# A change to a kernel

A Trainium2 kernel in raw Bass for eight cores. Each change is traced through the code before it is run; then its result is given, and at the end why.

## The reference

~~~python
import jax, jax.numpy as jnp
from jax import lax
import numpy as np
D_MODEL = 1024
BATCH = 32
SEQ = 2048
DEPTH = 2
HEAD_DIM = 64
N_Q_HEADS = 16
N_KV_HEADS = 4
GQA_GROUP = N_Q_HEADS // N_KV_HEADS
ATTN_WIDTH = N_Q_HEADS * HEAD_DIM
KV_WIDTH = N_KV_HEADS * HEAD_DIM
WINDOW = 128
BLOCK = WINDOW
CONV_WIDTH = D_MODEL
CONV_K = 3
D_FF = 4 * D_MODEL
RMS_EPS = 1e-6
NEG_INF = -1e30
IN_SPLIT_SIZES = (ATTN_WIDTH, KV_WIDTH, KV_WIDTH, CONV_WIDTH, CONV_WIDTH, CONV_WIDTH, D_MODEL, D_MODEL)
IN_COLS = sum(IN_SPLIT_SIZES)
kernel_name = "hybrid_swa_sink_alibi_shortconv_gated_block"
def rmsnorm(x, g):
    xf = x.astype(jnp.float32)
    y = xf * lax.rsqrt(jnp.mean(xf * xf, axis=-1, keepdims=True) + RMS_EPS)
    return (y * g.astype(jnp.float32)).astype(x.dtype)
def alibi_slopes():
    h = np.arange(1, N_Q_HEADS + 1, dtype=np.float32)
    return jnp.asarray(np.power(np.float32(2.0), -8.0 * h / N_Q_HEADS), dtype=jnp.float32)
def sliding_window_sink_attention(q, k, v, sinks):
    B, S = q.shape[0], q.shape[1]
    nblk = S // BLOCK
    qb = q.reshape(B, nblk, BLOCK, N_KV_HEADS, GQA_GROUP, HEAD_DIM)
    kb = k.reshape(B, nblk, BLOCK, N_KV_HEADS, HEAD_DIM)
    vb = v.reshape(B, nblk, BLOCK, N_KV_HEADS, HEAD_DIM)
    pad = ((0, 0), (1, 0), (0, 0), (0, 0), (0, 0))
    k_band = jnp.concatenate([jnp.pad(kb[:, :-1], pad), kb], axis=2)
    v_band = jnp.concatenate([jnp.pad(vb[:, :-1], pad), vb], axis=2)
    qb = jnp.moveaxis(qb, 1, 0)
    k_band = jnp.moveaxis(k_band, 1, 0)
    v_band = jnp.moveaxis(v_band, 1, 0)
    r = jnp.arange(BLOCK)[:, None]
    j = jnp.arange(2 * BLOCK)[None, :]
    dist = BLOCK + r - j
    in_window = (dist >= 0) & (dist < WINDOW)
    slopes = alibi_slopes().reshape(N_KV_HEADS, GQA_GROUP)
    bias = -slopes[:, :, None, None] * dist.astype(jnp.float32)[None, None]
    sink = sinks.astype(jnp.float32).reshape(1, N_KV_HEADS, GQA_GROUP, 1, 1)
    scale = HEAD_DIM ** -0.5
    def one_block(args):
        qi, ki, vi, i = args
        s = jnp.einsum('bqhgd,bkhd->bhgqk', qi, ki, preferred_element_type=jnp.float32) * scale + bias
        valid = in_window & ((i - 1) * BLOCK + j >= 0)
        s = jnp.where(valid, s, NEG_INF)
        m = jnp.maximum(jnp.max(s, axis=-1, keepdims=True), sink)
        p = jnp.exp(s - m)
        denom = jnp.sum(p, axis=-1, keepdims=True) + jnp.exp(sink - m)
        return jnp.einsum('bhgqk,bkhd->bqhgd', (p / denom).astype(vi.dtype), vi)
    out = lax.map(one_block, (qb, k_band, v_band, jnp.arange(nblk)))
    return jnp.moveaxis(out, 0, 1).reshape(B, S, ATTN_WIDTH)
def gated_short_conv(b_gate, c_gate, u, conv_w, conv_b):
    y = c_gate * u
    z = lax.conv_general_dilated(
        y, conv_w[:, None, :], window_strides=(1,), padding=[(CONV_K - 1, 0)],
        dimension_numbers=('NWC', 'WIO', 'NWC'), feature_group_count=CONV_WIDTH)
    return b_gate * (z + conv_b)
def setup_inputs(seed: int = 0) -> dict:
    key = jax.random.key(seed)
    ks = jax.random.split(key, 18)
    f32 = jnp.float32
    nrm = lambda k, shape, s: jax.random.normal(k, shape, f32) * s
    return {
        "x": nrm(ks[0], (BATCH, SEQ, D_MODEL), 1.0),
        "g_mix": 1.0 + nrm(ks[1], (DEPTH, D_MODEL), 0.02),
        "w_in": nrm(ks[2], (DEPTH, D_MODEL, IN_COLS), D_MODEL ** -0.5),
        "b_gates": nrm(ks[3], (DEPTH, 2 * D_MODEL), 0.02),
        "sinks": nrm(ks[4], (DEPTH, N_Q_HEADS), 1.0),
        "w_attn_out": nrm(ks[5], (DEPTH, ATTN_WIDTH, D_MODEL), ATTN_WIDTH ** -0.5),
        "conv_w": nrm(ks[6], (DEPTH, CONV_K, CONV_WIDTH), CONV_K ** -0.5),
        "conv_b": nrm(ks[7], (DEPTH, CONV_WIDTH), 0.02),
        "w_conv_out": nrm(ks[8], (DEPTH, CONV_WIDTH, D_MODEL), CONV_WIDTH ** -0.5),
        "w_o": nrm(ks[9], (DEPTH, D_MODEL, D_MODEL), D_MODEL ** -0.5),
        "g_mlp": 1.0 + nrm(ks[10], (DEPTH, D_MODEL), 0.02),
        "w_up": nrm(ks[11], (DEPTH, D_MODEL, D_FF), D_MODEL ** -0.5),
        "w_down": nrm(ks[12], (DEPTH, D_FF, D_MODEL), D_FF ** -0.5),
        "g_final": 1.0 + nrm(ks[13], (D_MODEL,), 0.02),
    }
def reference(x, g_mix, w_in, b_gates, sinks, w_attn_out, conv_w, conv_b, w_conv_out, w_o,
              g_mlp, w_up, w_down, g_final):
    B, S, _ = x.shape
    split_idx = list(np.cumsum(IN_SPLIT_SIZES)[:-1])
    for l in range(DEPTH):
        h = rmsnorm(x, g_mix[l])
        proj = jnp.einsum('bsd,dc->bsc', h, w_in[l])
        q, k, v, cb, cc, cu, ga, gc = jnp.split(proj, split_idx, axis=-1)
        q = q.reshape(B, S, N_Q_HEADS, HEAD_DIM)
        k = k.reshape(B, S, N_KV_HEADS, HEAD_DIM)
        v = v.reshape(B, S, N_KV_HEADS, HEAD_DIM)
        y_attn = jnp.einsum('bse,ed->bsd', sliding_window_sink_attention(q, k, v, sinks[l]), w_attn_out[l])
        y_conv = jnp.einsum('bse,ed->bsd', gated_short_conv(cb, cc, cu, conv_w[l], conv_b[l]), w_conv_out[l])
        gate_a = jax.nn.sigmoid(ga + b_gates[l, :D_MODEL])
        gate_c = jax.nn.sigmoid(gc + b_gates[l, D_MODEL:])
        merged = gate_a * y_attn + gate_c * y_conv
        x = x + jnp.einsum('bsd,de->bse', merged, w_o[l])
        h2 = rmsnorm(x, g_mlp[l])
        u = jnp.square(jax.nn.relu(jnp.einsum('bsd,df->bsf', h2, w_up[l])))
        x = x + jnp.einsum('bsf,fd->bsd', u, w_down[l])
    return rmsnorm(x, g_final)
~~~

## The kernel

This version passes the check below.

~~~python
import numpy as np
import ml_dtypes
import concourse.bass as bass
import concourse.mybir as mybir
from concourse.bass_utils import run_bass_kernel_spmd
F32 = mybir.dt.float32
BF16 = mybir.dt.bfloat16
AF = mybir.ActivationFunctionType
ALU = mybir.AluOpType
D = 1024
KC = 8
T = 512
NBLK = 4
L_FULL = 2
SEQ = 2048
N_CORES = 8
NQH = 16
HD = 64
EPS = 1e-6
NWSLOT = 5
NPSB = 8
SPASS = (1, 2, 0, 1, 2)
XP = 4
WP = 4
TDMA = 3
OQ, OK_, OV, OCB, OCC, OCU, OGA, OGC = 0, 1024, 1280, 1536, 2560, 3584, 4608, 5632
HE = [0, 1, 2, 3, 8, 9, 10, 11]
HO = [4, 5, 6, 7, 12, 13, 14, 15]
def _win_perm():
    cols = []
    for c in range(8):
        cols += list(range(OQ + HE[c] * 64, OQ + HE[c] * 64 + 64))
        cols += list(range(OQ + HO[c] * 64, OQ + HO[c] * 64 + 64))
    cols += list(range(OK_, OK_ + 256))
    cols += list(range(OV, OV + 256))
    for i in range(8):
        cols += list(range(OCC + 128 * i, OCC + 128 * i + 128))
        cols += list(range(OCU + 128 * i, OCU + 128 * i + 128))
        cols += list(range(OCB + 128 * i, OCB + 128 * i + 128))
        cols += list(range(OGC + 128 * i, OGC + 128 * i + 128))
    cols += list(range(OGA, OGA + 1024))
    return np.asarray(cols, dtype=np.int64)
MQ, MKV, MC, MGA = 0, 1024, 1536, 5632
def _tile_catalogue():
    t = [("win", 0, MQ, 512), ("win", 0, MQ + 512, 512), ("win", 0, MKV, 512)]
    t += [("win", 0, MC + 512 * i, 512) for i in range(8)]
    t += [("wco", 0, 512 * jg, 512) for jg in range(2)]
    for jg in range(2):
        t += [("win", 0, MGA + 512 * jg, 512), ("wao", 0, 512 * jg, 512)]
    t += [("wo", 0, 512 * og, 512) for og in range(2)]
    t += [("wup", 0, 512 * fg, 512) for fg in range(8)]
    t += [("wdn", 1024 * kq, 512 * og, 512) for og in range(2) for kq in range(4)]
    return t
T512 = _tile_catalogue()
TIDX = {k: i for i, k in enumerate(T512)}
class Prog:
    ENG = ["pe", "act", "dve", "pool", "sp"]
    def __init__(self):
        self.q = {e: [] for e in self.ENG}
        self.cnt = {}
        self.seen = {e: {} for e in self.ENG}
        self.lastw = {}
        self.readers = {}
    def op(self, eng, fn, reads=(), writes=(), inc=True, dma=None):
        deps = {}
        def add(t):
            if t is None:
                return
            s, v = t
            if v > deps.get(s, 0):
                deps[s] = v
        for r in reads:
            add(self.lastw.get(r))
        for w in writes:
            add(self.lastw.get(w))
            rd = self.readers.get(w)
            if rd:
                for s, v in rd.items():
                    add((s, v))
        waits = []
        seen = self.seen[eng]
        for s, v in deps.items():
            if s == "pe" and eng == "pe":
                continue
            if v > seen.get(s, 0):
                waits.append((s, v))
                seen[s] = v
        if dma is not None:
            self.cnt[dma] = self.cnt.get(dma, 0) + 16
            tok = (dma, self.cnt[dma])
            incspec = (dma, 16)
        elif inc:
            self.cnt[eng] = self.cnt.get(eng, 0) + 1
            tok = (eng, self.cnt[eng])
            incspec = (eng, 1)
        else:
            tok = (eng, self.cnt.get(eng, 0) + 1)
            incspec = None
        self.q[eng].append((waits, fn, incspec))
        for r in reads:
            rd = self.readers.setdefault(r, {})
            if tok[1] > rd.get(tok[0], 0):
                rd[tok[0]] = tok[1]
        for w in writes:
            self.lastw[w] = tok
            self.readers[w] = {}
        return tok
    def final_wait(self, eng, toks):
        waits = []
        for s, v in toks:
            if v > self.seen[eng].get(s, 0):
                waits.append((s, v))
                self.seen[eng][s] = v
        self.q[eng].append((waits, None, None))
    def sem_keys(self):
        return list(self.cnt.keys())
def build_program(ntiles, depth, tiles_per_seq=4, dbg=None):
    nc = bass.Bass("TRN2", target_bir_lowering=False)
    L = depth
    dt = nc.dram_tensor
    N512 = len(T512)
    x_d = dt("x", [ntiles, 128, KC * T], F32, kind="ExternalInput").ap()
    out_d = dt("out", [ntiles, 128, KC * T], F32, kind="ExternalOutput").ap()
    w512_d = dt("w512", [L, N512, 128, KC * 512], F32, kind="ExternalInput").ap()
    NPV = L * 64 + 8
    pvec_d = dt("pvec", [128, NPV], F32, kind="ExternalInput").ap()
    sink_d = dt("sinkb", [128, L * 16], F32, kind="ExternalInput").ap()
    etab_d = dt("etab", [128, 2 * 16 * 128], F32, kind="ExternalInput").ap()
    idb_d = dt("identb", [128, 128], BF16, kind="ExternalInput").ap()
    scr512 = dt("wscr512", [L, N512, 128, KC * 512], BF16, kind="Internal").ap()
    sb = nc.alloc_sbuf_tensor
    big = sb("big", [128, 32, T], BF16)
    xT = sb("xT", [128, 2, KC, T], F32)
    hb = sb("hb", [128, KC, T], BF16)
    mbuf = sb("mbuf", [128, KC, T], F32)
    kT = sb("kT", [128, L, 2, 5 * 128], BF16)
    Vt = sb("Vt", [128, L, 5, 4 * 65], BF16)
    etab = sb("etab_s", [128, 2, 16, 128], F32)
    PT = sb("PT", [128, 4, 1024], BF16)
    sexp = sb("sexp", [128, 4, T], F32)
    ccs = sb("ccs", [128, T], F32)
    yb = sb("yb", [128, 2, T + 2], F32)
    zb = sb("zb", [128, 2, T], F32)
    yh = sb("yh", [128, L, 8, 2], F32)
    attn_n = sb("attn_n", [128, 3, D], BF16)
    den = sb("den", [128, 2, 8], F32)
    rden = sb("rden", [128, 2, 8], F32)
    wk = sb("wk", [128, 5, T], F32)
    ssb = sb("ssb", [128, T], BF16)
    mse = sb("mse", [128, T], F32)
    rst = sb("rst", [128, 3, T], F32)
    wbuf = sb("wbuf", [128, NWSLOT, KC, 512], BF16)
    pvec = sb("pvec_s", [128, NPV], F32)
    hbias = sb("hbias", [128, L, 16], F32)
    sexpk = sb("sinkexp", [128, L * 16], F32)
    epsc = sb("epsc", [128, 1], F32)
    identb = sb("identb_s", [128, 128], BF16)
    ones = sb("ones", [128, 128], BF16)
    psf = nc.alloc_psum_tensor("psf", [128, NPSB, 512], F32)
    P = Prog()
    P.sbuf_left = nc.sbuf_bytes_remaining
    def col(name, l, c):
        base = {"g_mix": 0, "g_mlp": 8, "b_ga": 16, "b_gc": 24, "cw0": 32, "cw1": 40, "cw2": 48, "cb": 56}[name]
        o = l * 64 + base + c
        return pvec[:, o:o + 1]
    def gfin(c):
        o = L * 64 + c
        return pvec[:, o:o + 1]
    PV_, SK_, ET_, ID_, ON_, EP_, HBI_ = [("c", i) for i in range(7)]
    def emit_xload(t, pieces=XP, after=()):
        b = t % 2
        n = KC // pieces
        for p in range(pieces):
            P.op("sp", lambda e, t=t, b=b, p=p, n=n: e.dma_start(
                out=xT[:, b, p * n:(p + 1) * n, :].rearrange("q a n -> q (a n)"),
                in_=x_d[t, :, p * n * T:(p + 1) * n * T]),
                reads=after, writes=[("xT", b, p * n + i) for i in range(n)], dma=("xl", b, p))
    P.op("sp", lambda e: e.dma_start(out=pvec[:], in_=pvec_d), writes=[PV_], dma=("cst", 0))
    emit_xload(0, KC)
    X0 = [("xT", 0, KC - 1)]
    P.op("sp", lambda e: e.dma_start(out=sexpk[:], in_=sink_d), reads=X0, writes=[SK_], dma=("cst", 1))
    P.op("sp", lambda e: e.dma_start(out=identb[:], in_=idb_d), reads=X0, writes=[ID_], dma=("cst", 2))
    P.op("sp", lambda e: e.dma_start(out=etab[:].rearrange("p a h q -> p (a h q)"), in_=etab_d), reads=X0, writes=[ET_], dma=("cst", 3))
    P.q["sp"][-1][0].append((("w", 1), 16))
    P.op("dve", lambda e: e.memset(ones[:], 1.0), writes=[ON_])
    P.op("dve", lambda e: e.memset(epsc[:], EPS), writes=[EP_])
    P.op("dve", lambda e: e.memset(Vt[:], 1.0), writes=[("V", l, s) for l in range(L) for s in range(5)])
    for l in range(L):
        P.op("dve", lambda e, l=l: e.tensor_scalar(hbias[:, l, :], pvec[:, l * 64 + 16:l * 64 + 32], 0.5, None, ALU.mult),
             reads=[PV_], writes=[HBI_])
    wtiles = []
    sp_at = []
    cur = {"t": 0}
    def wget(kind, l, r0, c0, ncol):
        i = len(wtiles)
        slot = i % NWSLOT
        res = ("w", slot)
        rd = dict(P.readers.get(res, {}))
        wtiles.append(((kind, l, r0, c0, ncol), slot, rd, cur["t"]))
        fill = i // NWSLOT + 1
        P.lastw[res] = (res, 16 * fill)
        P.readers[res] = {}
        P.cnt[res] = 16 * fill
        if i == 0:
            for p in range(WP - 1):
                P.lastw[("wf", p)] = (("wf", p), 16)
                P.cnt[("wf", p)] = 16
        sp_at.append(len(P.q["sp"]))
        return slot
    def emit_weight_dmas():
        seen = P.seen["pool"]
        q = P.q["pool"]
        st_cnt = {}
        stored = {}
        stores = []
        def need(s, v, waits):
            if v > seen.get(s, 0):
                waits.append((s, v))
                seen[s] = v
        nth = {}
        for i, ((kind, l, r0, c0, ncol), slot, rd, t_) in enumerate(wtiles):
            idx = TIDX[(kind, r0, c0, ncol)]
            scr = scr512[l, idx]
            srcf = w512_d[l, idx]
            key = (l, idx)
            if key not in nth:
                nth[key] = len(nth)
            fill = i // NWSLOT + 1
            waits = []
            for s, v in rd.items():
                need(s, v, waits)
            if i in (1, 2):
                need(("xl", 0, KC // 2 * i - 1), 16, waits)
            if st_cnt.get(slot, 0):
                need(("ws", slot), st_cnt[slot], waits)
            dst = wbuf[:, slot, :, 0:ncol]
            if key in stored:
                need(stored[key][0], stored[key][1], waits)
                s_ = scr.rearrange("p (kc n) -> p kc n", kc=KC)
            else:
                s_ = srcf.rearrange("p (kc n) -> p kc n", kc=KC)
            np_ = WP if i == 0 else 1
            n_ = KC // np_
            for p in range(np_):
                q.append((waits if p == 0 else [], (lambda e, dst=dst, s_=s_, p=p, n_=n_: e.dma_start(
                    out=dst[:, p * n_:(p + 1) * n_, :], in_=s_[:, p * n_:(p + 1) * n_, :])),
                    (("w", slot) if p == np_ - 1 else ("wf", p), 16)))
            if key not in stored and t_ == (1 if nth[key] < 10 else SPASS[nth[key] % len(SPASS)]):
                st_cnt[slot] = st_cnt.get(slot, 0) + 16
                P.cnt[("ws", slot)] = st_cnt[slot]
                stored[key] = (("ws", slot), st_cnt[slot])
                d_ = scr.rearrange("p (kc n) -> p kc n", kc=KC)
                stores.append((sp_at[max(i - 1, 0)], ([(("w", slot), 16 * fill)], (lambda e, dst=dst, d_=d_: e.dma_start(
                    out=d_, in_=dst)), (("ws", slot), 16))))
        for at, item in reversed(stores):
            P.q["sp"].insert(at, item)
    psstate = {"n": 0, "ring": list(range(NPSB))}
    def psget():
        r = psstate["ring"]
        b = r[psstate["n"] % len(r)]
        psstate["n"] += 1
        return b
    rr = {}
    def ring(name, n):
        v = rr.get(name, 0)
        rr[name] = v + 1
        return v % n
    def mm(b, lhsT, rhs, start, stop, reads, inc):
        P.op("pe", lambda e: e.matmul(psf[:, b, :], lhsT, rhs, start=start, stop=stop),
             reads=reads, writes=[("ps", b)], inc=inc)
    def mm_group(b, slot, c0, src):
        for kc in range(KC):
            ap, res = src(kc)
            mm(b, wbuf[:, slot, kc, c0:c0 + 128], ap, kc == 0, kc == KC - 1, [("w", slot), res], kc == KC - 1)
    def mm_outer(bs, slot, src):
        for kc in range(KC):
            ap, res = src(kc)
            p = kc * WP // KC
            wres = ("wf", p) if len(wtiles) == 1 and p < WP - 1 else ("w", slot)
            for c, b in enumerate(bs):
                mm(b, wbuf[:, slot, kc, c * 128:(c + 1) * 128], ap, kc == 0, kc == KC - 1,
                   [wres, res], kc == KC - 1)
    def bigc(i):
        return big[:, i, :]
    H0, Q0, CV0, AT0 = 0, 8, 16, 24
    def s_hb(kc):
        return hb[:, kc, :], ("hb", kc)
    def s_h0(kc):
        return bigc(H0 + kc), ("big", H0 + kc)
    def s_cv(kc):
        return bigc(CV0 + kc), ("big", CV0 + kc)
    def s_at(kc):
        return bigc(AT0 + kc), ("big", AT0 + kc)
    def stat_chunk(xb, kc):
        acc = sexp[:, 0, :]
        if kc == 0:
            P.op("act", lambda e: e.activation(acc, xT[:, xb, kc, :], AF.Square),
                 reads=[("xT", xb, kc)], writes=[("sx", 0)])
            return
        s = 1 + ring("sq", 3)
        P.op("act", lambda e: e.activation(sexp[:, s, :], xT[:, xb, kc, :], AF.Square),
             reads=[("xT", xb, kc)], writes=[("sx", s)])
        if kc == KC - 1:
            P.op("dve", lambda e: e.tensor_tensor(ssb[:], acc, sexp[:, s, :], ALU.add),
                 reads=[("sx", 0), ("sx", s)], writes=[("ssb",)])
        else:
            P.op("dve", lambda e: e.tensor_tensor(acc, acc, sexp[:, s, :], ALU.add),
                 reads=[("sx", 0), ("sx", s)], writes=[("sx", 0)])
    def stat_mm():
        b = psget()
        mm(b, ones[:], ssb[:], True, True, [ON_, ("ssb",)], True)
        return b
    def stat_fin(b, r, power):
        P.op("act", lambda e: e.activation(mse[:], psf[:, b, :], AF.Ln, bias=epsc[:, 0:1], scale=1.0 / D),
             reads=[("ps", b), EP_], writes=[("mse",)])
        P.op("act", lambda e: e.activation(rst[:, r, :], mse[:], AF.Exp, scale=power),
             reads=[("mse",)], writes=[("rst", r)])
    R1, R2, RF = 0, 1, 2
    def norm_chunk(dst, dres, xb, kc, g, r):
        P.op("dve", lambda e: e.scalar_tensor_tensor(dst, xT[:, xb, kc, :], g, rst[:, r, :], ALU.mult, ALU.mult),
             reads=[("xT", xb, kc), ("rst", r), PV_], writes=[dres])
    def h_ahead(xb, kc):
        norm_chunk(hb[:, kc, :], ("hb", kc), xb, kc, col("g_mix", 0, kc), R1)
    def emit_final(t, pieces):
        xb = t % 2
        for kc in range(KC):
            norm_chunk(xT[:, xb, kc, :], ("xT", xb, kc), xb, kc, gfin(kc), RF)
            if (kc + 1) % (KC // pieces) == 0:
                n = KC // pieces
                k0 = kc + 1 - n
                P.op("sp", lambda e, k0=k0, n=n: e.dma_start(
                    out=out_d[t, :, k0 * T:(k0 + n) * T],
                    in_=xT[:, xb, k0:k0 + n, :].rearrange("q a n -> q (a n)")),
                    reads=[("xT", xb, k0 + i) for i in range(n)], dma=("xo", xb, kc))
    fin = []
    for kc in range(KC):
        P.op("dve", lambda e, kc=kc: e.tensor_scalar(hb[:, kc, :], xT[:, 0, kc, :], col("g_mix", 0, kc), None, ALU.mult),
             reads=[("xT", 0, kc), PV_], writes=[("hb", kc)])
        stat_chunk(0, kc)
    def emit_layer(t, l):
        xb = t % 2
        first = (t % tiles_per_seq == 0)
        last_of_seq = (t % tiles_per_seq == tiles_per_seq - 1)
        late = l > 0 or t == 0
        s_h = s_h0 if late else s_hb
        psstate["ring"] = list(range(NPSB))
        def q_evict(b, c):
            if not late:
                P.op("act", lambda e: e.activation(bigc(Q0 + c), psf[:, b, :], AF.Copy, scale=0.125),
                     reads=[("ps", b)], writes=[("big", Q0 + c)])
            else:
                P.op("dve", lambda e: e.scalar_tensor_tensor(bigc(Q0 + c), psf[:, b, :], 0.125, rst[:, R1, :], ALU.mult, ALU.mult),
                     reads=[("ps", b), ("rst", R1)], writes=[("big", Q0 + c)])
        def h_mix(kc):
            norm_chunk(bigc(H0 + kc), ("big", H0 + kc), xb, kc, col("g_mix", l, kc), R1)
        slot = wget("win", l, 0, MQ, 512)
        bs = [psget() for _ in range(4)]
        mm_outer(bs, slot, s_hb)
        if late:
            stat_fin(stat_mm(), R1, -0.5)
            h_mix(0)
            h_mix(1)
        for c in range(4):
            q_evict(bs[c], c)
        if late:
            for kc in range(2, KC):
                h_mix(kc)
        slot = wget("win", l, 0, MQ + 512, 512)
        for c in range(4):
            b = psget()
            mm_group(b, slot, c * 128, s_hb)
            if fin and c == 0:
                stat_fin(stat_mm(), RF, -0.5)
            q_evict(b, 4 + c)
        slot = wget("win", l, 0, MKV, 512)
        for cc_ in range(2):
            b = psget()
            mm_group(b, slot, cc_ * 128, s_hb)
            if late:
                P.op("dve", lambda e, b=b, cc_=cc_: e.tensor_tensor(kT[:, l, cc_, 128:640], psf[:, b, :], rst[:, R1, :], ALU.mult),
                     reads=[("ps", b), ("rst", R1)], writes=[("kT", l, 1 + s_) for s_ in range(4)])
            else:
                P.op("act", lambda e, b=b, cc_=cc_: e.activation(kT[:, l, cc_, 128:640], psf[:, b, :], AF.Copy),
                     reads=[("ps", b)], writes=[("kT", l, 1 + s_) for s_ in range(4)])
        for blk in range(NBLK):
            b = psget()
            for kc in range(KC):
                ap, res = s_h(kc)
                P.op("pe", lambda e, b=b, slot=slot, kc=kc, blk=blk, ap=ap: e.matmul(
                    psf[:, b, 0:256], ap[:, blk * 128:(blk + 1) * 128], wbuf[:, slot, kc, 256:512],
                    start=(kc == 0), stop=(kc == KC - 1)),
                    reads=[("w", slot), res], writes=[("ps", b)], inc=(kc == KC - 1))
            P.op("act", lambda e, b=b, blk=blk: e.activation(
                Vt[:, l, 1 + blk, :].rearrange("p (g d) -> p g d", g=4)[:, :, 0:64],
                psf[:, b, 0:256].rearrange("p (g d) -> p g d", g=4), AF.Copy),
                reads=[("ps", b)], writes=[("V", l, 1 + blk)])
        if fin:
            emit_final(fin.pop(0), XP)
        if t == 0 and l == 0:
            P.op("act", lambda e: e.activation(sexpk[:], sexpk[:], AF.Exp), reads=[SK_], writes=[SK_])
        emit_mix(t, l, s_h, first, last_of_seq)
        psstate["ring"] = list(range(NPSB))
        gq = []
        def ga(j, sg):
            bg = psget()
            mm_group(bg, sg, (j % 4) * 128, s_h)
            gs = ring("gate", 3)
            P.op("act", lambda e: e.activation(wk[:, gs, :], psf[:, bg, :], AF.Tanh, bias=hbias[:, l, j:j + 1], scale=0.5),
                 reads=[("ps", bg), HBI_], writes=[("wk", gs)])
            gq.append(gs)
        def ya(j, sw):
            by = psget()
            mm_group(by, sw, (j % 4) * 128, s_at)
            gs = gq.pop(0)
            ts = 3 + ring("tmpb", 2)
            P.op("dve", lambda e: e.scalar_tensor_tensor(wk[:, ts, :], wk[:, gs, :], 1.0, psf[:, by, :], ALU.add, ALU.mult),
                 reads=[("ps", by), ("wk", gs)], writes=[("wk", ts)])
            P.op("dve", lambda e: e.tensor_tensor(bigc(CV0 + j), wk[:, ts, :], mbuf[:, j, :], ALU.add),
                 reads=[("wk", ts), ("m", j)], writes=[("big", CV0 + j)])
        sgs, sws = {}, {}
        seq = [("g", 0), ("g", 1), ("g", 2)]
        for j in range(8):
            seq.append(("y", j))
            if j + 3 < 8:
                seq.append(("g", j + 3))
        for kind, j in seq:
            if kind == "g":
                if j // 4 not in sgs:
                    sgs[j // 4] = wget("win", l, 0, MGA + 512 * (j // 4), 512)
                ga(j, sgs[j // 4])
            else:
                if j // 4 not in sws:
                    sws[j // 4] = wget("wao", l, 0, 512 * (j // 4), 512)
                ya(j, sws[j // 4])
        def wo_evict(b, j):
            P.op("dve", lambda e: e.scalar_tensor_tensor(xT[:, xb, j, :], psf[:, b, :], 0.5, xT[:, xb, j, :], ALU.mult, ALU.add),
                 reads=[("ps", b), ("xT", xb, j)], writes=[("xT", xb, j)])
            P.op("act", lambda e: e.activation(hb[:, j, :], xT[:, xb, j, :], AF.Copy, scale=col("g_mlp", l, j)),
                 reads=[("xT", xb, j), PV_], writes=[("hb", j)])
        slot = wget("wo", l, 0, 0, 512)
        bs = [psget() for _ in range(4)]
        mm_outer(bs, slot, s_cv)
        for j in range(4):
            wo_evict(bs[j], j)
        slot = wget("wo", l, 0, 512, 512)
        for j in range(4, 8):
            b = psget()
            mm_group(b, slot, (j - 4) * 128, s_cv)
            wo_evict(b, j)
            stat_chunk(xb, j - 4)
        def up_evict(b, f):
            rs = ring("relu", 3)
            P.op("act", lambda e: e.activation(wk[:, rs, :], psf[:, b, :], AF.Relu),
                 reads=[("ps", b)], writes=[("wk", rs)])
            P.op("dve", lambda e: e.tensor_tensor(bigc(f), wk[:, rs, :], wk[:, rs, :], ALU.mult),
                 reads=[("wk", rs)], writes=[("big", f)])
        for fg in range(8):
            slot = wget("wup", l, 0, 512 * fg, 512)
            if fg == 0:
                bs = [psget() for _ in range(4)]
                mm_outer(bs, slot, s_hb)
                for ff in range(4):
                    up_evict(bs[ff], ff)
                continue
            for ff in range(4):
                b = psget()
                mm_group(b, slot, ff * 128, s_hb)
                up_evict(b, 4 * fg + ff)
                if fg == 1:
                    stat_chunk(xb, 4 + ff)
            if fg == 2:
                stat_fin(stat_mm(), R2, -1.0)
        ahead = l == L - 1 and t + 1 < ntiles
        if ahead:
            nxb = (t + 1) % 2
        for og in range(2):
            bs = [psget() for _ in range(4)]
            for kq in range(4):
                slot = wget("wdn", l, 1024 * kq, 512 * og, 512)
                for jj in range(4):
                    for kc in range(KC):
                        f = kq * 8 + kc
                        mm(bs[jj], wbuf[:, slot, kc, jj * 128:(jj + 1) * 128], bigc(f), f == 0, f == 31,
                           [("w", slot), ("big", f)], kc == KC - 1)
                if og == 0 and ahead:
                    if kq == 0:
                        for kc in range(KC):
                            stat_chunk(nxb, kc)
                    if kq == 1:
                        stat_fin(stat_mm(), R1, -0.5)
            if og == 0 and ahead:
                for kc in range(KC):
                    h_ahead(nxb, kc)
            for jj in range(4):
                j = 4 * og + jj
                ts = 3 + ring("tmpb", 2)
                P.op("dve", lambda e, b=bs[jj], ts=ts: e.tensor_tensor(wk[:, ts, :], psf[:, b, :], rst[:, R2, :], ALU.mult),
                     reads=[("ps", bs[jj]), ("rst", R2)], writes=[("wk", ts)])
                P.op("dve", lambda e, ts=ts, j=j: e.tensor_tensor(xT[:, xb, j, :], wk[:, ts, :], xT[:, xb, j, :], ALU.add),
                     reads=[("wk", ts), ("xT", xb, j)], writes=[("xT", xb, j)])
                if l + 1 < L:
                    P.op("act", lambda e, j=j: e.activation(hb[:, j, :], xT[:, xb, j, :], AF.Copy, scale=col("g_mix", l + 1, j)),
                         reads=[("xT", xb, j), PV_], writes=[("hb", j)])
            for j in range(4 * og, 4 * og + 4):
                stat_chunk(xb, j)
    def emit_mix(t, l, s_h, first, last_of_seq):
        psstate["ring"] = [4, 5, 6, 7]
        fill = []
        cv = {"prev": None}
        def emit_cb():
            slot_, i_, s_ = cv["prev"]
            bcb = psget()
            mm_group(bcb, slot_, 256, s_h)
            P.op("dve", lambda e: e.tensor_tensor(bigc(CV0 + i_), psf[:, bcb, :], zb[:, s_, :], ALU.mult),
                 reads=[("ps", bcb), ("z", s_)], writes=[("big", CV0 + i_)])
        cslot = {}
        def conv_c(i):
            cslot[i] = wget("win", l, 0, MC + 512 * i, 512)
            bcc = psget()
            mm_group(bcc, cslot[i], 0, s_h)
            P.op("act", lambda e: e.activation(ccs[:], psf[:, bcc, :], AF.Copy),
                 reads=[("ps", bcc)], writes=[("ccs",)])
        def conv_u(i):
            bcu = psget()
            mm_group(bcu, cslot[i], 128, s_h)
            s = ring("conv", 2)
            if first:
                P.op("dve", lambda e: e.memset(yb[:, s, 0:2], 0.0), writes=[("ybh", s)])
            else:
                P.op("dve", lambda e: e.tensor_copy(yb[:, s, 0:2], yh[:, l, i, :]),
                     reads=[("yh", l, i)], writes=[("ybh", s)])
            P.op("dve", lambda e: e.tensor_tensor(yb[:, s, 2:T + 2], psf[:, bcu, :], ccs[:], ALU.mult),
                 reads=[("ps", bcu), ("ccs",)], writes=[("yb", s)])
            P.op("act", lambda e: e.activation(zb[:, s, :], yb[:, s, 2:T + 2], AF.Identity, bias=col("cb", l, i), scale=col("cw2", l, i)),
                 reads=[("yb", s), PV_], writes=[("z", s)])
            P.op("dve", lambda e: e.scalar_tensor_tensor(zb[:, s, :], yb[:, s, 1:T + 1], col("cw1", l, i), zb[:, s, :], ALU.mult, ALU.add),
                 reads=[("yb", s), ("ybh", s), ("z", s)], writes=[("z", s)])
            P.op("dve", lambda e: e.scalar_tensor_tensor(zb[:, s, :], yb[:, s, 0:T], col("cw0", l, i), zb[:, s, :], ALU.mult, ALU.add),
                 reads=[("yb", s), ("ybh", s), ("z", s)], writes=[("z", s)])
            if not last_of_seq:
                P.op("dve", lambda e: e.tensor_copy(yh[:, l, i, :], yb[:, s, T:T + 2]),
                     reads=[("yb", s)], writes=[("yh", l, i)])
            cv["prev"] = (cslot[i], i, s)
        def gc(j):
            bg = psget()
            mm_group(bg, cslot[j], 384, s_h)
            P.op("act", lambda e: e.activation(mbuf[:, j, :], psf[:, bg, :], AF.Tanh, bias=hbias[:, l, 8 + j:9 + j], scale=0.5),
                 reads=[("ps", bg), HBI_], writes=[("m", j)])
        sws = {}
        def yc(j):
            if j // 4 not in sws:
                sws[j // 4] = wget("wco", l, 0, 512 * (j // 4), 512)
            by = psget()
            mm_group(by, sws[j // 4], (j % 4) * 128, s_cv)
            P.op("dve", lambda e: e.scalar_tensor_tensor(mbuf[:, j, :], mbuf[:, j, :], 1.0, psf[:, by, :], ALU.add, ALU.mult),
                 reads=[("ps", by), ("m", j)], writes=[("m", j)])
        for i in range(8):
            fill.append(lambda i=i: conv_c(i))
            if i > 0:
                fill.append(emit_cb)
            fill.append(lambda i=i: conv_u(i))
            if i < 6:
                fill.append(lambda i=i: gc(i))
        fill.append(emit_cb)
        fill.append(lambda: gc(6))
        fill.append(lambda: gc(7))
        for j in range(8):
            fill.append(lambda j=j: yc(j))
        def F(n):
            for _ in range(n):
                if fill:
                    fill.pop(0)()
        def emit_scores(blk, gp, st):
            kbs = [1] if (first and blk == 0) else [0, 1]
            for kb in kbs:
                slot_k = blk + kb
                for p in range(2):
                    b = 2 * kb + p
                    P.op("pe", lambda e, p=p, b=b, slot_k=slot_k: e.matmul(
                        psf[:, b, :].rearrange("p (a q) -> p a q", a=4),
                        kT[p * 64:(p + 1) * 64, l, gp, slot_k * 128:(slot_k + 1) * 128],
                        big[p * 64:(p + 1) * 64, Q0 + 4 * gp:Q0 + 4 * gp + 4, blk * 128:(blk + 1) * 128],
                        start=True, stop=True),
                        reads=[("kT", l, slot_k)] + [("big", Q0 + 4 * gp + a) for a in range(4)],
                        writes=[("ps", b)], inc=True)
            for kb in kbs:
                sx = [("sx", 2 * kb), ("sx", 2 * kb + 1)]
                P.op("act", lambda e, kb=kb: e.activation(sexp[:, 2 * kb:2 * kb + 2, :], psf[:, 2 * kb:2 * kb + 2, :], AF.Exp),
                     reads=[("ps", 2 * kb), ("ps", 2 * kb + 1)], writes=sx)
                P.op("dve", lambda e, kb=kb: e.tensor_tensor(
                    PT[:, 2 * st + kb, :],
                    sexp[:, 2 * kb:2 * kb + 2, :].rearrange("p a n -> p (a n)"),
                    etab[:, kb, 8 * gp:8 * gp + 8, :].rearrange("p a n -> p (a n)"), ALU.mult),
                    reads=sx + [ET_], writes=[("PT", 2 * st + kb)])
            return blk, gp, st, kbs
        by_dma = t >= TDMA
        ablk = [ring("an", 3) for _ in range(NBLK)]
        def emit_pv(unit):
            blk, gp, st, kbs = unit
            an = ablk[blk]
            for p in range(2):
                g = 2 * gp + p
                for a in range(4):
                    for ki, kb in enumerate(kbs):
                        P.op("pe", lambda e, a=a, kb=kb, ki=ki, p=p, g=g: e.matmul(
                            psf[:, p, a * 65:(a + 1) * 65], PT[:, 2 * st + kb, p * 512 + a * 128:p * 512 + (a + 1) * 128],
                            Vt[:, l, blk + kb, g * 65:(g + 1) * 65], start=(ki == 0), stop=(ki == len(kbs) - 1)),
                            reads=[("PT", 2 * st + kb), ("V", l, blk + kb)], writes=[("ps", p)],
                            inc=(a == 3 and ki == len(kbs) - 1))
            ds = ring("den", 2)
            pv = psf[:, 0:2, 0:260].rearrange("p b (a d) -> p b a d", a=4)
            bk = [("ps", 0), ("ps", 1)]
            P.op("dve", lambda e: e.tensor_tensor(
                den[:, ds, :].rearrange("p (b a) -> p b a", b=2), pv[:, :, :, 64],
                sexpk[:, l * 16 + 8 * gp:l * 16 + 8 * gp + 8].rearrange("p (b a) -> p b a", b=2), ALU.add),
                reads=bk + [SK_], writes=[("den", ds)])
            P.op("dve", lambda e: e.reciprocal(rden[:, ds, :], den[:, ds, :]),
                 reads=[("den", ds)], writes=[("rden", ds)])
            P.op("dve", lambda e: e.tensor_tensor(
                attn_n[:, an, gp * 512:(gp + 1) * 512].rearrange("p (b a d) -> p b a d", b=2, a=4),
                pv[:, :, :, 0:64],
                rden[:, ds, :].rearrange("p (b a) -> p b a", b=2).unsqueeze(3).broadcast_to([128, 2, 4, 64]), ALU.mult),
                reads=bk + [("rden", ds)], writes=[("attn_n", an, 2 * gp), ("attn_n", an, 2 * gp + 1)])
        def emit_tr(blk):
            an = ablk[blk]
            if by_dma:
                P.op("sp", lambda e: e.dma_start_transpose(
                    out=big[:, AT0:AT0 + 8, blk * 128:(blk + 1) * 128], in_=attn_n[:, an, :]),
                    reads=[("attn_n", an, g) for g in range(4)], writes=[("big", AT0 + j) for j in range(8)], dma=("tr", blk))
                return
            b = 2
            pst = psf[:, b, :].bitcast(BF16)
            for j in range(8):
                P.op("pe", lambda e, j=j: e.transpose(pst[:, j * 128:(j + 1) * 128], attn_n[:, an, j * 128:(j + 1) * 128], identb[:]),
                     reads=[("attn_n", an, j // 2), ID_], writes=[("ps", b)], inc=(j == 7))
            P.op("act", lambda e: e.activation(
                big[:, AT0:AT0 + 8, blk * 128:(blk + 1) * 128], pst.rearrange("p (a q) -> p a q", a=8), AF.Copy),
                reads=[("ps", b)], writes=[("big", AT0 + j) for j in range(8)])
        units = [(blk, gp) for blk in range(NBLK) for gp in range(2)]
        pend = None
        tr = []
        for n, (blk, gp) in enumerate(units):
            u = emit_scores(blk, gp, n % 2)
            F(1 if by_dma and n > 3 else 2)
            if tr:
                emit_tr(tr.pop(0))
            if pend is not None:
                emit_pv(pend)
                if pend[1] == 1 and by_dma:
                    emit_tr(pend[0])
                elif pend[1] == 1:
                    tr.append(pend[0])
            F(3 if by_dma or n < 7 else 1)
            pend = u
        emit_pv(pend)
        if by_dma:
            emit_tr(pend[0])
        while fill:
            F(1)
        if not by_dma:
            emit_tr(pend[0])
        if not last_of_seq:
            P.op("dve", lambda e: e.tensor_copy(kT[:, l, :, 0:128], kT[:, l, :, 512:640]),
                 reads=[("kT", l, 4)], writes=[("kT", l, 0)])
            P.op("dve", lambda e: e.tensor_copy(Vt[:, l, 0, :], Vt[:, l, 4, :]),
                 reads=[("V", l, 4)], writes=[("V", l, 0)])
    for t in range(ntiles):
        cur["t"] = t
        for l in range(L):
            emit_layer(t, l)
            if l == 0 and t + 1 < ntiles:
                emit_xload(t + 1, after=[("big", H0)] if t == 0 else ())
        fin.append(t)
    psstate["ring"] = list(range(NPSB))
    stat_fin(stat_mm(), RF, -0.5)
    emit_final(fin.pop(0), KC)
    emit_weight_dmas()
    P.final_wait("sp", [(k, v) for k, v in P.cnt.items() if isinstance(k, tuple) and k[0] == "xo"])
    sems = {}
    for k in P.sem_keys():
        nm = "s_" + ("_".join(str(z) for z in k) if isinstance(k, tuple) else str(k))
        sems[k] = nc.alloc_semaphore(nm)
    def runner(name):
        def body(e):
            for waits, fn, inc in P.q[name]:
                for s, v in waits:
                    e.wait_ge(sems[s], v)
                if fn is None:
                    continue
                ins = fn(e)
                if inc is not None:
                    ins.then_inc(sems[inc[0]], inc[1])
        return body
    with nc.Block() as block:
        block.tensor(runner("pe"))
        block.scalar(runner("act"))
        block.vector(runner("dve"))
        block.gpsimd(runner("pool"))
        block.sync(runner("sp"))
    return nc, P
def host_consts(depth):
    slopes = np.power(np.float32(2.0), -8.0 * np.arange(1, NQH + 1, dtype=np.float32) / NQH).astype(np.float32)
    j = np.arange(128)[:, None]
    r = np.arange(128)[None, :]
    et = np.zeros((128, 2, NQH, 128), dtype=np.float32)
    for h in range(NQH):
        dprev = (128 + r - j).astype(np.float32)
        dcur = (r - j).astype(np.float32)
        et[:, 0, h, :] = np.where(j > r, np.exp(-slopes[h] * np.maximum(dprev, 0.0)), 0.0)
        et[:, 1, h, :] = np.where(j <= r, np.exp(-slopes[h] * np.maximum(dcur, 0.0)), 0.0)
    identb = np.eye(128, dtype=np.float32).astype(ml_dtypes.bfloat16)
    return et.reshape(128, -1), identb
def prep_weights(inputs, depth):
    L = depth
    perm = _win_perm()
    ws = {
        "win": np.asarray(inputs["w_in"], dtype=np.float32)[:L][:, :, perm],
        "wao": np.asarray(inputs["w_attn_out"], dtype=np.float32),
        "wco": np.asarray(inputs["w_conv_out"], dtype=np.float32),
        "wo": np.asarray(inputs["w_o"], dtype=np.float32),
        "wup": np.asarray(inputs["w_up"], dtype=np.float32),
        "wdn": np.asarray(inputs["w_down"], dtype=np.float32),
    }
    def tiled(tiles):
        out = np.empty((L, len(tiles), 128, KC * tiles[0][3]), dtype=np.float32)
        for l in range(L):
            for i, (kind, r0, c0, n) in enumerate(tiles):
                blk = ws[kind][l, r0:r0 + 1024, c0:c0 + n]
                out[l, i] = blk.reshape(KC, 128, n).transpose(1, 0, 2).reshape(128, KC * n)
        return out
    def cols(v):
        return np.asarray(v, dtype=np.float32).reshape(8, 128).T
    pv = np.zeros((128, L * 64 + 8), dtype=np.float32)
    for l in range(L):
        o = l * 64
        pv[:, o + 0:o + 8] = cols(inputs["g_mix"][l])
        pv[:, o + 8:o + 16] = cols(inputs["g_mlp"][l])
        pv[:, o + 16:o + 24] = cols(np.asarray(inputs["b_gates"])[l, :D])
        pv[:, o + 24:o + 32] = cols(np.asarray(inputs["b_gates"])[l, D:])
        pv[:, o + 32:o + 40] = cols(np.asarray(inputs["conv_w"])[l, 0])
        pv[:, o + 40:o + 48] = cols(np.asarray(inputs["conv_w"])[l, 1])
        pv[:, o + 48:o + 56] = cols(np.asarray(inputs["conv_w"])[l, 2])
        pv[:, o + 56:o + 64] = cols(inputs["conv_b"][l])
    pv[:, L * 64:L * 64 + 8] = cols(inputs["g_final"])
    sinkb = np.ascontiguousarray(np.broadcast_to(np.asarray(inputs["sinks"], dtype=np.float32)[:L].reshape(1, L * 16), (128, L * 16)))
    et, identb = host_consts(L)
    shared = {
        "w512": tiled(T512),
        "pvec": pv, "sinkb": sinkb, "etab": et, "identb": identb,
    }
    return shared
_CACHE = {}
def run(inputs, depth=L_FULL, seq=SEQ, dbg=None):
    x = np.asarray(inputs["x"], dtype=np.float32)
    B, S, _ = x.shape
    assert S == seq and B % N_CORES == 0
    bpc = B // N_CORES
    tiles_per_seq = S // T
    ntiles = bpc * tiles_per_seq
    key = (ntiles, depth, tiles_per_seq, dbg)
    if key not in _CACHE:
        _CACHE[key] = build_program(ntiles, depth, tiles_per_seq, dbg)[0]
    nc = _CACHE[key]
    shared = prep_weights(inputs, depth)
    in_maps = []
    for c in range(N_CORES):
        m = dict(shared)
        xc = x[c * bpc:(c + 1) * bpc].reshape(ntiles, T, KC, 128)
        m["x"] = np.ascontiguousarray(xc.transpose(0, 3, 2, 1)).reshape(ntiles, 128, KC * T)
        in_maps.append(m)
    res = run_bass_kernel_spmd(nc, in_maps, core_ids=list(range(N_CORES)))
    outs = [np.asarray(r["out"], dtype=np.float32).reshape(ntiles, 128, KC, T).transpose(0, 3, 2, 1).reshape(bpc, S, D)
            for r in res.results]
    return np.concatenate(outs, axis=0)
def kernel(**inputs):
    return run(inputs)
~~~

## The check

Each version is built for the chip and then run in the instruction-level simulator with its race detector on. The run must end, and the outputs must be finite and agree with the reference within bounds. A version can fail by a data race, a semaphore race, a deadlock, NaN or inf, wrong values, a read of memory that it has not written, or a refusal by the build. The simulator fills memory that was never written with NaN and refuses most reads of bytes that still belong to an earlier tile.

## Change 1, to the kernel above

~~~diff
--- before.py
+++ after.py
@@ -19,9 +19,10 @@
 EPS = 1e-6
 NWSLOT = 5
 NPSB = 8
-SPASS = (1, 2, 0, 1, 2)
+SPASS = (1, 2, 3, 2, 0, 3, 2, 1, 3, 2)
 XP = 4
 WP = 4
+FPOOL = 3
 TDMA = 3
 OQ, OK_, OV, OCB, OCC, OCU, OGA, OGC = 0, 1024, 1280, 1536, 2560, 3584, 4608, 5632
 HE = [0, 1, 2, 3, 8, 9, 10, 11]
@@ -125,7 +126,7 @@
     NPV = L * 64 + 8
     pvec_d = dt("pvec", [128, NPV], F32, kind="ExternalInput").ap()
     sink_d = dt("sinkb", [128, L * 16], F32, kind="ExternalInput").ap()
-    etab_d = dt("etab", [128, 2 * 16 * 128], F32, kind="ExternalInput").ap()
+    dist_d = dt("dist", [128, 2 * 128], F32, kind="ExternalInput").ap()
     idb_d = dt("identb", [128, 128], BF16, kind="ExternalInput").ap()
     scr512 = dt("wscr512", [L, N512, 128, KC * 512], BF16, kind="Internal").ap()
     sb = nc.alloc_sbuf_tensor
@@ -180,8 +181,7 @@
     X0 = [("xT", 0, KC - 1)]
     P.op("sp", lambda e: e.dma_start(out=sexpk[:], in_=sink_d), reads=X0, writes=[SK_], dma=("cst", 1))
     P.op("sp", lambda e: e.dma_start(out=identb[:], in_=idb_d), reads=X0, writes=[ID_], dma=("cst", 2))
-    P.op("sp", lambda e: e.dma_start(out=etab[:].rearrange("p a h q -> p (a h q)"), in_=etab_d), reads=X0, writes=[ET_], dma=("cst", 3))
-    P.q["sp"][-1][0].append((("w", 1), 16))
+    P.op("sp", lambda e: e.dma_start(out=ccs[:, 0:256], in_=dist_d), reads=X0, writes=[("ccs",)], dma=("cst", 3))
     P.op("dve", lambda e: e.memset(ones[:], 1.0), writes=[ON_])
     P.op("dve", lambda e: e.memset(epsc[:], EPS), writes=[EP_])
     P.op("dve", lambda e: e.memset(Vt[:], 1.0), writes=[("V", l, s) for l in range(L) for s in range(5)])
@@ -208,8 +208,8 @@
         sp_at.append(len(P.q["sp"]))
         return slot
     def emit_weight_dmas():
-        seen = P.seen["pool"]
-        q = P.q["pool"]
+        seen = {}
+        q = []
         st_cnt = {}
         stored = {}
         stores = []
@@ -254,6 +254,7 @@
                     out=d_, in_=dst)), (("ws", slot), 16))))
         for at, item in reversed(stores):
             P.q["sp"].insert(at, item)
+        P.q["pool"][:0] = q
     psstate = {"n": 0, "ring": list(range(NPSB))}
     def psget():
         r = psstate["ring"]
@@ -324,7 +325,11 @@
     def emit_final(t, pieces):
         xb = t % 2
         for kc in range(KC):
-            norm_chunk(xT[:, xb, kc, :], ("xT", xb, kc), xb, kc, gfin(kc), RF)
+            if t + 1 == ntiles and kc < FPOOL:
+                P.op("pool", lambda e, kc=kc: e.tensor_tensor(xT[:, xb, kc, :], xT[:, xb, kc, :], rst[:, RF, :], ALU.mult),
+                     reads=[("xT", xb, kc), ("rst", RF)], writes=[("xT", xb, kc)])
+            else:
+                norm_chunk(xT[:, xb, kc, :], ("xT", xb, kc), xb, kc, gfin(kc), RF)
             if (kc + 1) % (KC // pieces) == 0:
                 n = KC // pieces
                 k0 = kc + 1 - n
@@ -358,6 +363,11 @@
         mm_outer(bs, slot, s_hb)
         if late:
             stat_fin(stat_mm(), R1, -0.5)
+        if t == 0 and l == 0:
+            for h in range(NQH):
+                P.op("act", lambda e, h=h: e.activation(etab[:, :, h, :], ccs[:, 0:256].rearrange("p (b r) -> p b r", b=2), AF.Exp,
+                                                        scale=-(2.0 ** (-8.0 * (h + 1) / NQH))),
+                     reads=[("ccs",)], writes=[ET_])
             h_mix(0)
             h_mix(1)
         for c in range(4):
@@ -501,8 +511,14 @@
                 if l + 1 < L:
                     P.op("act", lambda e, j=j: e.activation(hb[:, j, :], xT[:, xb, j, :], AF.Copy, scale=col("g_mix", l + 1, j)),
                          reads=[("xT", xb, j), PV_], writes=[("hb", j)])
-            for j in range(4 * og, 4 * og + 4):
-                stat_chunk(xb, j)
+                if l + 1 == L:
+                    stat_chunk(xb, j)
+                    if t + 1 == ntiles and j < FPOOL:
+                        P.op("act", lambda e, j=j: e.activation(xT[:, xb, j, :], xT[:, xb, j, :], AF.Copy, scale=gfin(j)),
+                             reads=[("xT", xb, j), PV_], writes=[("xT", xb, j)])
+            if l + 1 < L:
+                for j in range(4 * og, 4 * og + 4):
+                    stat_chunk(xb, j)
     def emit_mix(t, l, s_h, first, last_of_seq):
         psstate["ring"] = [4, 5, 6, 7]
         fill = []
@@ -640,8 +656,9 @@
         pend = None
         tr = []
         for n, (blk, gp) in enumerate(units):
+            F(1 if n == 0 else 0)
             u = emit_scores(blk, gp, n % 2)
-            F(1 if by_dma and n > 3 else 2)
+            F(1 if n == 0 or by_dma and n > 3 else 2)
             if tr:
                 emit_tr(tr.pop(0))
             if pend is not None:
@@ -650,7 +667,7 @@
                     emit_tr(pend[0])
                 elif pend[1] == 1:
                     tr.append(pend[0])
-            F(3 if by_dma or n < 7 else 1)
+            F((4 if n == 6 else 3) if by_dma else 3 if n < 7 else 1)
             pend = u
         emit_pv(pend)
         if by_dma:
@@ -699,17 +716,11 @@
         block.sync(runner("sp"))
     return nc, P
 def host_consts(depth):
-    slopes = np.power(np.float32(2.0), -8.0 * np.arange(1, NQH + 1, dtype=np.float32) / NQH).astype(np.float32)
     j = np.arange(128)[:, None]
     r = np.arange(128)[None, :]
-    et = np.zeros((128, 2, NQH, 128), dtype=np.float32)
-    for h in range(NQH):
-        dprev = (128 + r - j).astype(np.float32)
-        dcur = (r - j).astype(np.float32)
-        et[:, 0, h, :] = np.where(j > r, np.exp(-slopes[h] * np.maximum(dprev, 0.0)), 0.0)
-        et[:, 1, h, :] = np.where(j <= r, np.exp(-slopes[h] * np.maximum(dcur, 0.0)), 0.0)
+    d = np.concatenate([np.where(j > r, 128 + r - j, 30000), np.where(j <= r, r - j, 30000)], axis=1).astype(np.float32)
     identb = np.eye(128, dtype=np.float32).astype(ml_dtypes.bfloat16)
-    return et.reshape(128, -1), identb
+    return d, identb
 def prep_weights(inputs, depth):
     L = depth
     perm = _win_perm()
@@ -743,10 +754,10 @@
         pv[:, o + 56:o + 64] = cols(inputs["conv_b"][l])
     pv[:, L * 64:L * 64 + 8] = cols(inputs["g_final"])
     sinkb = np.ascontiguousarray(np.broadcast_to(np.asarray(inputs["sinks"], dtype=np.float32)[:L].reshape(1, L * 16), (128, L * 16)))
-    et, identb = host_consts(L)
+    d, identb = host_consts(L)
     shared = {
         "w512": tiled(T512),
-        "pvec": pv, "sinkb": sinkb, "etab": et, "identb": identb,
+        "pvec": pv, "sinkb": sinkb, "dist": d, "identb": identb,
     }
     return shared
 _CACHE = {}
~~~

### Trace

1. The diff, hunk by hunk.
- `SPASS` grows to ten entries with values 0 to 3, and `FPOOL = 3` is new.
- The DRAM input `etab` [128, 4096] becomes `dist` [128, 256].
- The load with semaphore `("cst", 3)` now fills `ccs[:, 0:256]`, and its hand-added wait on `("w", 1)` is gone.
- `emit_weight_dmas` builds a fresh list and puts it in front of the pool queue.
- `emit_final` moves chunks 0 to 2 of the last tile to a pool `tensor_tensor`.
- `emit_layer` gains an `if t == 0 and l == 0:` block of 16 Exp activations into `etab`, between `stat_fin` and `h_mix(0)`.
- The down-projection tail interleaves `stat_chunk` for the last layer and pre-scales three chunks by `gfin`.
- `emit_mix` alters the `F` counts.
- The host code builds `d` in place of the exponential table.

2. `SPASS`. A tile with `nth` of 10 or more is stored in pass `SPASS[nth % 10]`, at most 3, and `ntiles` is 16, so every key is stored. Can a store block the SP queue in a cycle, now that stores also come in pass 3, which issues transposes there? The store for tile i sits at `sp_at[i-1]` and waits for fill i. That fill needs the PE readers of tile i-5 and earlier stores. The closest overlaps are these: `wao` 0 is read by y0 to y3, and the tile five later is `wo` 1 or `wup` 0, emitted after them; conv tile k is finished before tile k+4 is fetched. Every reader of i-5 is therefore emitted before the store's place, and later SP items are not among its needs. No cycle appears. The reload waits on `stored[key]`, and the slot's refill waits on `("ws", slot)`, so the store's reads and writes are ordered.

3. `dist` into `ccs`. The write names `("ccs",)`, and the activations read `("ccs",)`, so they wait on `("cst", 3)` at 16. `conv_c` later writes `ccs` with `writes=[("ccs",)]` and collects the ACT readers' token, because `op` skips same-engine waits only for `pe`. `ccs` holds 512 floats, so columns 0 to 255 fit. The dropped `("w", 1)` wait only delayed a 2 MiB load; no consumer relied on it for data.

4. Values of the table. Output `etab[:, :, h, :]` is [128, 2, 128], and the input viewed as `p b r` is the same shape. The scale is `-(2.0 ** (-8.0 * (h + 1) / NQH))`, the old negative slope. Masked entries are 30000; at the smallest slope, 2^-8, the exponent is -117, and exp(-117) is about 1e-51, below fp32's range, so it becomes 0. The Trainium skill's ScalarE page gives the function as `func(scale * in + bias)`, with Exp of -Inf equal to 0. All 16 writes name `ET_`, and the DVE product in `emit_scores` reads `ET_`, so it waits for the sixteenth. The block is emitted in the first layer, before any scores.

5. What became of the lines after that block? In the version before, the text was `if late:` followed at twelve spaces by `stat_fin(...)`, `h_mix(0)` and `h_mix(1)`. The new line `if t == 0 and l == 0:` stands at eight spaces, and its `for` loop stands at twelve. The unchanged `h_mix(0)` and `h_mix(1)` remain at twelve spaces. They now belong to the body of `if t == 0 and l == 0:`, after the loop, and no longer to `if late:`.

6. First trip, t = 0, l = 0: both conditions hold, so `h_mix(0)`, `h_mix(1)` and then `range(2, KC)` give all eight chunks. Next trip, t = 0, l = 1: `late` is true and `s_h` is `s_h0`, but the new condition is false. Only chunks 2 to 7 are written, by `for kc in range(2, KC): h_mix(kc)`. A middle trip, t = 5, l = 0: `late` is false and `s_hb` is used, so nothing is missing there. t = 5 or t = 15 with l = 1: chunks 0 and 1 are again missing.

7. Who last wrote `big[:, 0, :]` and `big[:, 1, :]` when layer 1 reads them? `H0` is 0. In layer 0 the up-projection ran `up_evict(b, f)` with f = 0 and 1, writing `bigc(f)` with squared ReLU values. No write to those chunks comes between that and layer 1's readers. The V matmuls, `conv_c`, `conv_u`, `emit_cb`, `gc` and `ga` all take `s_h`, so for kc = 0 and 1 they multiply layer 1's weight rows by layer 0's MLP activations instead of the normalised input. Two of eight contraction chunks are wrong.

8. Does this show as something other than wrong values? The readers name `("big", 0)` and `("big", 1)`, whose `lastw` is a DVE token, so the accesses are ordered. The bytes are initialised and finite. Q and K use `hb` and stay right. V, the convolution and both gates of layer 1 are wrong on every tile. Tanh bounds the gates, and V and the convolution stay finite sums of finite activations, so NaN does not follow.

9. Pool queue. The weight DMAs come first, and the three pool multiplies come last, with waits formed by `op` for pool. They wait on `rst` RF and on the ACT pre-scaling, and `dma_start` to `out` waits on the pool token. Operands are SBUF only, which GpSimd may access. `seen = {}` equals the former empty map. The multiplies cover separate chunks, so no pool instruction reads what another pool instruction wrote.

10. Tail of the down projection. For l = 1, `stat_chunk(xb, j)` squares x before the Copy with `gfin(j)` overwrites it; the Copy reads and writes `("xT", xb, j)`, so the order is held. Chunks 0 to 2 become x·g and then x·g·rst, the intended product.

11. `F` counts. Popping one filler before the first scores uses banks 4 to 7, away from banks 0 to 3. `while fill: F(1)` empties the rest, so no filler is lost or reordered against the others.

12. Weighing. The added synchronisation, pool work and table all hold. The certain fault is the re-parented `h_mix(0)` and `h_mix(1)`: layer 1 consumes stale MLP activations in a quarter of its V, convolution and gate inputs, on every schedule. The run is expected to end with finite outputs well outside the bounds.

Verdict before the run: it gives wrong values (chance of passing: 3 in 100).

### Result

The version gave wrong values.

~~~text
output 0 (32, 2048, 1024): relative error 5.475e-01 (under 2e-2 is asked for); farthest at (22, 479, 925): 1.2664140462875366 for -2.5106918811798096
~~~

## Trying a fix

Steps 5 to 7 found it: h_mix(0) and h_mix(1) fell under `if t == 0 and l == 0:`, so layer 1 reads layer 0's MLP activations in big chunks 0 and 1. The relative error 5.475e-01 against 2e-2, farthest at (22, 479, 925), is that finite damage, present in every tile.

~~~diff
--- before.py
+++ after.py
@@ -369,4 +369,5 @@
                                                         scale=-(2.0 ** (-8.0 * (h + 1) / NQH))),
                      reads=[("ccs",)], writes=[ET_])
+        if late:
             h_mix(0)
             h_mix(1)
~~~

With `if late:` restored in front of the two calls, layer 1 writes all eight chunks of the normalised input before its V, convolution and gate matmuls, and t = 0, l = 0 keeps its order of instructions. No count, semaphore or space changes. The remaining risk is a second fault hidden by the wrong values, such as in the longer SPASS or the pool multiplies; the trace found those ordered. Chance of passing: 93 in 100.

The patched version passed the check.

The run confirms that once `if late:` owns the two calls again, the outputs agree with the reference; the patched version was not run on a chip. The patch cures the fault: every layer 1 trip now writes all eight normalised chunks. The statement before the run that no count changes is false: against the failing version, the two calls run again in layer 1 of each of the 16 tiles, which makes 32 more DVE instructions, and the later values of the `dve` count rise with them. The patch adds no wait by hand, since `op` forms the waits for these instructions and their readers, and it gives up no part of the change. The new `SPASS`, pool multiplies and `F` counts passed only together, so none is proven alone. The code shows no other place to mend.

## Why change 1 failed

The deciding rule is Python's block structure, applied to the printed code: a line belongs to the nearest header above it with a smaller indent. Before the change that header was `if late:`, the same flag that sets `s_h` to `s_h0`, so the chunks were written whenever they were to be read. A chip would run the same instruction streams as the failing version's simulation, so its results would be wrong too (not run).

The trace in hindsight. The forecast was right. Step 5 decided it by following the indent of the unchanged lines; steps 6 and 7 gave the affected trips and the stale contents. Recounted: 16 heads give 16 activations; 30000 times 2^-8 is about 117; at t = 5, l = 1 six chunks are written and two are missing. The result settles step 8's expectation of finite output. The patched version keeps the table, the pool multiplies, the altered `F` counts and the new `SPASS`, so the conclusions of steps 2, 3, 4, 9, 10 and 11 held together in the simulator; that settles nothing about the chip.

To carry over. When a hunk inserts an `if` or another block header in the middle of an existing indented block, check which condition now owns the unchanged lines after it, and run the loop for a trip where the old condition holds and the new one does not.
